# A change to a kernel

A Trainium2 kernel in raw Bass. Each change is traced through the code before it is run; then its result is given, and at the end why.

## The inputs

From the reference program:

~~~python
D_MODEL = 1024
BATCH = 1
SEQ = 128
DEPTH = 2
DEC_BATCH = 1
DEC_SEQ = 512
PAST_LEN = 128
GRID_W = 64
N_EVEN = (DEPTH + 1) // 2
N_ODD = DEPTH // 2
CHUNK = 128
Q_BLOCK = 128
EPS = 1e-6
RET_HEADS = 8
RET_DK = 64
RET_DV = 128
RET_Q = RET_HEADS * RET_DK
RET_V = RET_HEADS * RET_DV
SSM_D_INNER = 1024
SSM_HEADDIM = 64
SSM_HEADS = SSM_D_INNER // SSM_HEADDIM
SSM_GROUPS = 4
SSM_RATIO = SSM_HEADS // SSM_GROUPS
SSM_STATE = 128
SSM_XBC = SSM_D_INNER + 2 * SSM_GROUPS * SSM_STATE
HYB_IN = 2 * RET_Q + 2 * RET_V + SSM_D_INNER + SSM_XBC + SSM_HEADS
HYB_MIX = RET_V + SSM_D_INNER
ATT_HEADS = 16
ATT_KV_HEADS = 4
ATT_RATIO = ATT_HEADS // ATT_KV_HEADS
ATT_HD = 64
ATT_QKV = (ATT_HEADS + 2 * ATT_KV_HEADS) * ATT_HD
ROT_FREQS = ATT_HD // 4
ROPE_BASE = 10000.0
FFN_HIDDEN = 2816
kernel_name = 'hybrid_retention_ssd_gqa_prefix_dit_step'
~~~

The reference program's inputs, by name, type and shape:

~~~text
x_prompt: float32 [1, 128, 1024]
x_sample: float32 [1, 512, 1024]
state_ret: float32 [1, 1, 2, 8, 64, 128]
state_ssm: float32 [1, 1, 2, 16, 128, 64]
cache_attn_k: float32 [1, 1, 128, 4, 64]
cache_attn_v: float32 [1, 1, 128, 4, 64]
c: float32 [1, 1024]
c_ctx: float32 [1024]
w_mod: float32 [2, 1024, 6144]
b_mod: float32 [2, 6144]
norm_mix: float32 [2, 1024]
norm_ffn: float32 [2, 1024]
ffn_w_up: float32 [2, 1024, 5632]
ffn_conv_w: float32 [2, 3, 5632]
ffn_conv_b: float32 [2, 5632]
ffn_w_down: float32 [2, 2816, 1024]
hyb_w_in: float32 [1, 1024, 6160]
hyb_w_out: float32 [1, 2048, 1024]
ret_log_decay: float32 [1, 2, 8]
ret_gn_gain: float32 [1, 1024]
ssm_conv_w: float32 [1, 3, 2048]
ssm_conv_b: float32 [1, 2048]
ssm_a_log: float32 [1, 2, 16]
ssm_dt_bias: float32 [1, 2, 16]
ssm_d: float32 [1, 2, 16]
ssm_norm_gain: float32 [1, 1024]
attn_w_qkv: float32 [1, 1024, 1536]
attn_q_gain: float32 [1, 64]
attn_k_gain: float32 [1, 64]
attn_w_o: float32 [1, 1024, 1024]
~~~

## The kernel

This version passes the check below. Parts that the changes do not touch are left out, as marked.

~~~python
import concourse.bass as bass
from concourse import mybir
from contextlib import ExitStack
D_MODEL, SEQ, DEC, PAST = 1024, 128, 512, 128
KT = D_MODEL // 128
FFN = 2816
FT = FFN // 128
PARTS = [8, 7, 7]
FIRST = [0, 8, 15]
NCH = 5
TOK = 644
HALF = TOK // 2
# ... lines 13 to 17 left out
AH, AG, AR, AD = 16, 4, 4, 64
EPS = 1e-6
UNIT = 1024
RAW = 4
# ... lines 22 to 25 left out
C_EPS = C_RPOS + 4
# ... lines 27 to 61 left out
def build(nc, a, o):
# ... lines 63 to 65 left out
    ADD, SUB, MUL, MAX, MIN = ALU.add, ALU.subtract, ALU.mult, ALU.max, ALU.min
    class Stage:
        pass
    stages, order = {}, []
    def stage(name, K, M, src, fm=True):
        s = Stage()
        s.name, s.K, s.M, s.src, s.fm = name, K, M, src, fm
        s.u0 = sum(t.M for t in order)
        s.f0 = sum(t.M for t in order if t.fm)
        stages[name] = s
# ... lines 76 to 88 left out
        for n, (first, K) in enumerate(zip(FIRST, PARTS)):
# ... lines 90 to 94 left out
    stage("wo", KT, 8, a["attn_o"])
    ffn_stages(1)
# ... lines 97 to 108 stand in the diff
        def S(name):
            if name not in sems:
                sems[name] = ctx.enter_context(nc.semaphore(name))
            return sems[name]
        def sb(name, shape, dt=F32):
            return ctx.enter_context(nc.sbuf_tensor(name, shape, dt))
        cst = sb("cst", [128, C_ALL])
        ident = cst[:, C_ID:C_ID + 128]
        tri = [cst[:, C_TRIF:C_TRIF + 128], cst[:, C_TRIB:C_TRIB + 128]]
        ones = cst[:, C_ONES:C_ONES + 128]
        eps = cst[:, C_EPS:C_EPS + 1]
        x = sb("x", [128, KT, TOK])
        raw = sb("raw", [128, RAW, UNIT])
# ... lines 122 to 124 left out
        cond_r = sb("cond_r", [128, KT, 128])
# ... lines 126 to 138 left out
        ssq, rs = sb("ssq", [128, TOK]), sb("rs", [128, 2, NCH])
        hf2 = sb("hf2", [128, 2, TOK])
# ... lines 141 to 143 left out
        sq, tn = u_sb, t_sb
# ... lines 145 to 151 left out
        A0 = nc.sbuf_base
# ... lines 153 to 166 left out
        A = Region(A0, A_BYTES)
# ... lines 168 to 170 left out
        bTM = A("bTM", [128, NCH, 512])
        daTM = A("daTM", [128, NCH, 128])
        cum_r = A("cum_r", [128, NCH, 128], F32R)
# ... lines 174 to 185 left out
        Tx = hf2[:, :, 0:640].rearrange("p b (c t) -> p b c t", c=NCH)
        inter = nc.alloc_sbuf_tensor_at("inter", [128, 2, 4, 128], F32, offset=cond_at)
        sout = nc.alloc_sbuf_tensor_at("sout", [128, 2, 2, 4, 64], F32, offset=modrow_at)
# ... lines 189 to 194 stand in the diff
        qkT = A("qkT", [128, 8, TOK])
        kTM, vTM = A("kTM", [128, NCH, 512]), A("vTM", [128, NCH, 1024])
        gT = A("gT", [128, KT, TOK])
# ... lines 198 to 214 left out
        A = Region(A0, A_BYTES)
# ... lines 216 to 237 left out
        A = Region(A0, A_BYTES)
        hid_hi, hid_lo = A("hid_hi", [128, 8, TOK], F32R), A("hid_lo", [128, 8, TOK], F32R)
        ps = ctx.enter_context(nc.psum_tensor("ps", [128, 8, 512], F32))
        def pj(f):
            return ps[:, 2 * (f % 2):2 * (f % 2) + 2, 0:HALF]
        flat = ps[:, :, :].rearrange("p b c -> p (b c)")
        TP = flat[:, 2048:2048 + 640].rearrange("p (c t) -> p c t", c=NCH)
        B6, B7 = flat[:, 3072:3584], flat[:, 3584:4096]
# ... lines 246 to 267 left out
        MA = stages["modA"].M
        def sp_unit(sp, s, r, j):
# ... lines 270 to 277 stand in the diff
            if b >= UNITS:
                return
# ... lines 280 to 286 stand in the diff
                return
            n, i = KOF[b] * 128, b
            dve.wait_ge(S("w_hi"), i + 1 - MA + 4 * j)
            dve.tensor_tensor(w_lo[:, i % 2, 0:n], raw[:, b % RAW, 0:n], w_hi[:, i % 2, 0:n].bitcast(F32),
                              SUB).then_inc(S("w_lo"), 1)
# ... lines 292 to 299 left out
        def pe_unit(pe, s, r, j, X, used=None):
            b, f = s.u0 + r, s.f0 + r
            pe.wait_ge(S("w_lo"), b + 1 - MA + 2 * j)
            if f >= 2 or not isinstance(j, int):
                pe.wait_ge(S(f"pj_read{f % 2}"), f // 2 + j)
            for k in range(s.K):
                last = pe_tile(pe, s, r, k, b, f, X)
                if used and k < s.K - 1:
                    last.then_inc(S(used), 1)
# ... lines 309 to 321 stand in the diff
                    pe_begin(pe, s, r)
                low = None
# ... lines 324 to 330 left out
                if k == s.K - 1:
                    last.then_inc(S("pe_unit"), 1)
        def evac_wait(eng, s, r, j, step=4):
            eng.wait_ge(S("pe_unit"), s.u0 + r + 1 + step * j)
        def tp_read(s, r):
# ... lines 336 to 340 left out
        def tp_free(pe, t):
            pe.wait_ge(S("tp_read"), t)
        def tp_full(eng, t):
            eng.wait_ge(S("tp_full"), t + 1)
        H, HID = (h_hi, h_lo), (hid_hi, hid_lo)
# ... lines 346 to 361 stand in the diff
            slot = q % 2
            pe.wait_ge(S("mod_rows"), q + 1)
            for c in range(4):
                at = COLS0 + 8 * q + 2 * c
                last = pe.matmul(B7[:, at:at + 2], modrow[:, slot, c * 128:(c + 1) * 128],
                                 cst[:, C_COMB:C_COMB + 2], start=True, stop=True)
            last.then_inc(S("mod_cols"), 1)
        def pe_modA(pe):
# ... lines 370 to 381 stand in the diff
            if q >= 2:
# ... lines 383 to 394 stand in the diff
            act_split(act, MA)
        ALL_MODS = modT[:, :, :, :].rearrange("p l m g -> p (l m) g")
        ALL_BIAS = bmod[:, :, :].rearrange("p l m -> p (l m)")
        QA = 8
# ... lines 399 to 404 left out
        def sp_half(sp, i):
            for k in range(2):
                h = 2 * i + k
                if h >= 2:
                    sp.wait_ge(S("mod_mac"), 2 * (h - 1))
                sp.dma_start(mrawA[:, k, :], a["w_modB"][i:i + 1, :, k * 512:(k + 1) * 512].rearrange("a p n -> (a p) n")
                             ).then_inc(S(f"ld_half{k}"), 16)
        def sp_mod(sp, m):
            if m >= 4 * QA + 2:
                sp.wait_ge(S("mod_mac"), 4 * (m - 1))
            sp.dma_start(mrawB[:, m % 2, :], a["w_modB"][m:m + 1].rearrange("a p n -> (a p) n")).then_inc(S(f"ld_mod{m % 2}"), 16)
        def dve_mod_unit(dve, i):
            q, r = i // 4, i % 4
            for k in range(2):
                if i < 4 * QA:
                    w = mrawA[:, k, :]
                    dve.wait_ge(S(f"ld_half{k}"), 16 * (i + 1))
                else:
                    w = mrawB[:, i % 2, k * 512:(k + 1) * 512]
                    dve.wait_ge(S(f"ld_mod{i % 2}"), 16 * ((i - 4 * QA) // 2 + 1))
                for g in range(2):
                    n = 4 * i + 2 * k + g
                    c, acc = csil[:, 2 * r + k, g:g + 1], macc(q)[:, g, :]
                    if r == 0 and k == 0:
                        ins = dve.tensor_scalar(acc, w, c, None, MUL)
                    else:
                        dve.wait_ge(S("mod_mac"), n - 1)
                        ins = dve.scalar_tensor_tensor(acc, w, c, acc, MUL, ADD)
                    ins.then_inc(S("mod_mac"), 1)
            if r == 3:
                flip = flipA if q < QA else flipB
                if q:
                    dve.wait_ge(S("mod_part"), q)
                for g in range(2):
                    dve.wait_ge(S("mod_mac"), 4 * i + 3 + g)
                    dve.transpose(flip[:, 512 * g:512 * g + 512], macc(q)[:, g, :]).then_inc(S("mod_flip"), 1)
                dve.wait_ge(S("mod_flip"), 2 * q + 2)
                dve.tensor_reduce(part[:, q, :, :], flip[:, :].rearrange("p (g b c) -> p g b c", g=2, c=32), AX.X, ADD
                                  ).then_inc(S("mod_part"), 1)
# ... lines 444 to 450 left out
        def dve_mod(dve, name, cols):
# ... lines 452 to 459 left out
            else:
                src = B7[:, COLS0 + 2 * t0:COLS0 + 2 * t1].rearrange("p (m g) -> p m g", g=2)
                dve.tensor_tensor(ALL_MODS[:, t0:t1, :], src,
                                  ALL_BIAS[:, t0:t1].unsqueeze(2).to_broadcast([128, t1 - t0, 2]), ADD).then_inc(S("mod"), 1)
# ... lines 464 to 473 left out
        NORMS = ["norm00", "normS", "norm01", "norm10", "norm11"]
        APPLIED = ["norm00", "normS", "retT", "norm01", "norm10", "norm11"]
# ... lines 476 to 485 stand in the diff
            if name in WIDE and k == KT - 1:
                act.wait_ge(S("sq_add"), SQ0[name] + k - 1)
                if ready_a:
                    act.wait_ge(*ready_a)
                act.activation(sq[:, 1, half(0)], src_k[:, half(0)], ACT.Square).then_inc(S("sq_a"), 1)
                if ready:
                    act.wait_ge(*ready)
                act.activation(sq[:, 1, half(1)], src_k[:, half(1)], ACT.Square).then_inc(S("sq"), 1)
# ... lines 494 to 498 left out
            act.activation(sq[:, k % 2, :], src_k, ACT.Square).then_inc(S("sq"), 1)
        def dve_add_square(dve, name, k):
            n = SQ0[name] + k
            dve.wait_ge(S("sq"), KT * NORMS.index(name) + k + 1)
            if n:
                dve.wait_ge(S("sq_add"), n)
            if k == 0:
                dve.tensor_copy(ssq[:, :], sq[:, 0, :]).then_inc(S("sq_add"), 1)
            else:
                dve.tensor_tensor(ssq[:, :], ssq[:, :], sq[:, k % 2, :], ADD).then_inc(S("sq_add"), 1)
        MS = flat[:, 2048 + 640:2048 + 640 + NCH]
        def pe_ms(pe, name, use):
            pe.wait_ge(S("sq_add"), SQ0[name] + KT)
            tp_free(pe, use)
            for c in range(NCH):
                last = pe.matmul(MS[:, c:c + 1], ssq[:, chunk(c)], ones[:, 0:1], start=True, stop=True)
            last.then_inc(S("ms"), 1)
        def pe_wide(pe, name):
# ... lines 517 to 542 stand in the diff
        def act_warm(act):
# ... lines 544 to 553 stand in the diff
        GROUPS = ((PROMPT, 0), (SAMPLE, 128))
        def dve_apply(dve, name, src, scale, shift, hook=None):
            n0, wide = KT * APPLIED.index(name), name in WIDE
            def scaled(k):
                d = k
                if k == 0 and n0:
                    dve.wait_ge(S("h_hi"), n0)
# ... lines 561 to 567 stand in the diff
                dve.wait_ge(S("h_hi"), n0 + k + 1)
                for (c0, c1), at in GROUPS:
                    hi = h_hi[:, k, c0:c1].bitcast(F32)
                    if shift is None:
                        ins = dve.tensor_tensor(h_lo[:, k, c0:c1], tn[:, k % 2, c0:c1], hi, SUB)
# ... lines 573 to 597 stand in the diff
                    hi = h_hi[:, k, c0:c1]
                    if shift is None:
                        ins = act.activation(hi, tn[:, k % 2, c0:c1], ACT.Copy)
# ... lines 601 to 607 left out
        def act_conv_in(act, s, r, j, cw):
# ... lines 609 to 611 left out
            act.activation(two(u_sb[:, r % 2, :]), pj(s.f0 + r), ACT.Copy).then_inc(S("cv_u"), 1)
            act.activation(two(t_sb[:, r % 2, :]), pj(s.f0 + r), ACT.Identity, bias=cw[:, r + 4 * j, 3:4] if isinstance(j, int) else cw[:, ds(r + 4 * j, 1), 3],
                           scale=cw[:, r + 4 * j, 1:2] if isinstance(j, int) else cw[:, ds(r + 4 * j, 1), 1]).then_inc(tp_read(s, r), 1)
# ... lines 615 to 632 left out
        def pe_T(pe, name, i, src, ready):
            pe.wait_ge(*ready)
            tp_free(pe, tp_base[name] + i)
            for c in range(NCH):
                last = pe.transpose(TP[:, c, :], src[:, chunk(c)], ident)
            last.then_inc(S("tp_full"), 1)
        def dve_T(dve, name, i, dst):
            tp_full(dve, tpf_base[name] + i)
            dve.tensor_copy(dst, TP).then_inc(S("tp_read"), 1)
        PIECES = [(0, 0, 0, 128, 0), (1, 0, 130, HALF, 130), (1, 1, 0, 320, HALF)]
        def dve_residual(dve, s, r, gate, first=False):
# ... lines 644 to 650 left out
            ins.then_inc(tp_read(s, r), 1)
        def act_out_stage(act, s, norm=None):
            for r in range(s.M):
# ... lines 654 to 656 left out
                if norm:
                    f = s.f0 + r
                    act_square(act, norm, r, x[:, r, :], (tp_read(s, r), f // 2 + 1), (S("res_a"), WIDE.index(norm) if r == s.M - 1 else 0))
# ... lines 660 to 671 stand in the diff
                if not norm or r < s.M - 1:
                    dve_split(dve, s.u0 + r + 2)
                else:
                    dve_add_square(dve, norm, r - 1)
                dve_residual(dve, s, r, gate, norm and r == s.M - 1)
                if units is not None:
                    dve_mod_unit(dve, units + r)
                dve_late(dve, s, r)
                if r in hooks:
                    hooks[r]()
                if norm and 0 < r < s.M - 1:
                    dve_add_square(dve, norm, r - 1)
# ... lines 684 to 753 left out
        def act_dt(act):
# ... lines 755 to 763 left out
            act.activation(sT[:, 0, :], da2[:, :], ACT.Ln, bias=1.0).then_inc(S("da_e"), 1)
        def dve_dt(dve):
# ... lines 766 to 768 left out
            def step(ins):
                n[0] += 1
                ins.then_inc(S("da"), 1)
                dve.wait_ge(S("da"), n[0])
            dve.wait_ge(tp_read(s, 0), s.f0 // 2 + 1)
# ... lines 774 to 778 left out
            step(dve.scalar_tensor_tensor(sT[:, 1, :], sT[:, 1, :], -1.0, da2[:, :], ADD, SUB))
            step(dve.tensor_tensor(da1[:, :], da1[:, :], sT[:, 0, :], ADD))
            step(dve.tensor_tensor(da1[:, :], da1[:, :], sT[:, 1, :], SUB))
# ... lines 782 to 788 stand in the diff
            return ("Y0", 0) if p == 0 else ("Y", p - 1)
        def tp_at(use):
            return tp_base[use[0]] + use[1]
# ... lines 792 to 795 left out
        def pe_bT(pe, r):
            pe_T(pe, BT[r][0], BT[r][1], bcT[:, r, :], (S("silu"), 9 + r))
        def pe_G(pe, g):
# ... lines 799 to 802 left out
            last.then_inc(S("tp_full"), 1)
        def pe_cum(pe):
            pe.wait_ge(S("tp_read"), tp_base["da"] + 1)
            for c in range(NCH):
# ... lines 807 to 844 stand in the diff
                ins = act.activation(etot[:, k, 1, :], TOT[:, 4 - k, 1, :], ACT.Exp)
# ... lines 846 to 861 stand in the diff
                        dst = sT[:, r % 2, :]
                    else:
# ... lines 864 to 872 stand in the diff
            dve.tensor_scalar(ncum[:, :, :, :], CUM, -1.0, None, MUL)
            dve.tensor_copy(wdt[:, :, :, :], TOT).then_inc(S("cum_c"), 1)
            dve.wait_ge(S("cum_c"), 1)
            dve.tensor_tensor(wdt[:, :, :, :], wdt[:, :, :, :], CUM, SUB).then_inc(S("cum_d"), 1)
# ... lines 877 to 883 stand in the diff
                for r in range(8):
# ... lines 885 to 899 stand in the diff
        LOADS = ((0, 0), (0, 1), None, (1, 0), (1, 1))
        def load_bank(n):
            return flat[:, 512 * (n % 2):512 * (n % 2) + 512].rearrange("p (c t) -> p c t", c=4)
        def pe_decay(pe, p, i):
# ... lines 904 to 907 left out
            def pick(r, d):
                row = 32 * d + 2 * p + r
# ... lines 910 to 921 left out
        def act_decay(act, p, i):
# ... lines 923 to 926 left out
            for b in range(4):
                (r, d), c = (LOADS[i], b) if LOADS[i] else ((b // 2, b % 2), 4)
                ins = act.activation(E[2 * (p % 2) + r][:, d, c, :], load_bank(n)[:, b, :], ACT.Exp,
                                     bias=ncum[:, c, d, 2 * p + r:2 * p + r + 1])
# ... lines 931 to 952 left out
        def pe_out(pe, p, chunks):
# ... lines 954 to 966 left out
            if chunks[-1] == NCH - 1:
                last.then_inc(S("tp_full"), 1)
        def pe_ssd(pe):
# ... lines 970 to 976 stand in the diff
                if p < PAIRS:
# ... lines 978 to 992 left out
        def act_ssd(act):
            act.wait_ge(S("cum_d"), 2)
            act_G(act, 1)
            for p in range(PAIRS + 1):
                if p < PAIRS:
                    g, at = p // 2, 2 * (p % 2)
# ... lines 999 to 1018 left out
        def dve_ssd(dve):
            dve.wait_ge(S("ld_s0"), 16)
            for p in range(PAIRS):
# ... lines 1022 to 1045 left out
                for d in range(2):
                    dve.tensor_tensor(inter[:, d, :, :].rearrange("p c (h v) -> p c h v", h=2),
                                      ITP[:, :, d, :].rearrange("p c (h v) -> p c h v", h=2),
                                      ecum[:, 1:5, d, hs].unsqueeze(3).to_broadcast([128, 4, 2, 64]), MUL).then_inc(S("ssd_sc"), 1)
                dve.wait_ge(S("ssd_v"), 5 * p + 5)
                for d in range(2):
                    dve.wait_ge(S("ssd_sc"), 2 * p + d + 1)
                    if d:
                        dve.wait_ge(S("ssd_t"), 2 * p + 1)
# ... lines 1055 to 1061 stand in the diff
                xh = xs_chunks(p).rearrange("p c (h v) -> p c h v", h=2)
                def scaled(out, by):
                    pool.tensor_tensor(out.rearrange("p c (h v) -> p c h v", h=2), xh, by, MUL).then_inc(S("ssd_v"), 1)
# ... lines 1065 to 1070 left out
                for d in range(2):
                    at = 32 * d + 2 * p
# ... lines 1073 to 1154 left out
        def act_last_g(act):
# ... lines 1156 to 1158 left out
            act.activation(two(gT[:, 7, :]), pj(s.f0 + 7), ACT.Silu).then_inc(tp_read(s, 7), 1)
        def dve_ret_in(dve):
            for n, name in enumerate(("qk", "v", "g")):
                s = stages[name]
                for r in range(7 if name == "g" else 8):
# ... lines 1164 to 1167 left out
                    elif 4 <= i < 12:
                        dve_T(dve, "v", i - 4, vTM[:, :, (i - 4) * 128:(i - 3) * 128])
                    if name == "qk" and r == 2:
                        dve_rstd(dve, "normS")
# ... lines 1172 to 1178 stand in the diff
                for h in range(RH):
                    last = act.activation(m[:, h, :], cst[:, at:at + 128], ACT.Exp, scale=lrow[:, d * 8 + h:d * 8 + h + 1])
# ... lines 1181 to 1183 left out
            act.activation(rtot[:, :, :], lpair[:, :, :], ACT.Exp, scale=128.0).then_inc(S("ret_set"), 1)
# ... lines 1185 to 1191 left out
        def pe_ret(pe):
            all_read(pe, stages["wo_ssm"].f0 + 8)
            pe.wait_ge(S("tp_read"), tp_base["normS"] + 1)
# ... lines 1195 to 1229 left out
        def act_ret(act):
# ... lines 1231 to 1233 left out
            with act.Fori(0, 4) as p:
                for d in range(2):
                    for e in range(2):
                        act.activation(kw[:, d, :, 64 * e:64 * e + 64], kTM[:, :, ds(p * 128 + 64 * e, 64)], ACT.Copy,
                                       scale=rdec[:, 2 + d, ds(2 * p + e + 8 * d, 1)]).then_inc(S("ret_kw"), 1)
# ... lines 1239 to 1363 left out
        def act_flip(act, n):
# ... lines 1365 to 1370 left out
            else:
                for e in range(2):
                    for half in range(2):
                        to = K2h[64 * half:64 * half + 64, 2 * n + e, :, :]
# ... lines 1375 to 1377 left out
        def dve_flip(dve, n):
# ... lines 1379 to 1385 left out
            else:
                for e in range(2):
                    for half in range(2):
                        to = K2l[64 * half:64 * half + 64, 2 * n + e, :, :]
# ... lines 1390 to 1460 left out
                    dve.tensor_copy(vtok[:, :, (i - 2) * 128:(i - 1) * 128], TP).then_inc(S("tp_read"), 1)
# ... lines 1462 to 1473 left out
        PART_OF = ((0, 2), (2, 3), (3, 4), (4, 5))
# ... lines 1475 to 1483 left out
        def pe_att(pe):
            t0 = tp_base["att"]
            def scores(n):
                g, c, r = place(n)
                b0, b1 = blocks(c)
# ... lines 1489 to 1507 left out
            def values(u, part):
                g, c, _ = place(AR * u)
                b0, b1 = blocks(c)
                p0, p1 = PART_OF[part]
# ... lines 1512 to 1585 left out
        def dve_att(dve):
# ... lines 1587 to 1590 left out
            def share(u):
                dve.wait_ge(S("at_e"), AR * u + AR)
                at = AR * (u % 2)
# ... lines 1594 to 1600 left out
                dve.tensor_copy(PT[:, u % 2, 0:nb, r, :], TP[:, 0:nb, :]).then_inc(S("tp_read"), 1)
# ... lines 1602 to 1633 left out
        def pool_att(pool):
            for u in range(N_ATT // AR):
                at = AR * (u % 2)
# ... lines 1637 to 1639 left out
                pool.tensor_tensor(dg[:, u % 2, :, :], ident.unsqueeze(1).to_broadcast([128, AR, 128]),
                                   prs[:, at:at + AR].unsqueeze(2).to_broadcast([128, AR, 128]), MUL).then_inc(S("at_d"), 1)
        def gate(l, part):
            return lambda k, g: modcol(l, part, k, g)
        def gain(l, w):
            return lambda k, g: gains[:, l, w, k, g:g + 1]
        N_SMALL = 9
        block = ctx.enter_context(nc.Block())
# ... lines 1648 to 1665 stand in the diff
            for s in order[1:]:
                if s.name == "xs":
                    for r in range(8):
                        sp_unit(sp, s, r, 0)
                        if r == 1:
                            for t, src in small:
                                sp.dma_start(t, src).then_inc(S("ld_small"), 16)
                    continue
                if s.name == "bc":
                    sp.dma_start(s0[:, :, :, :], a["s_ssm"]).then_inc(S("ld_s0"), 16)
                if s.name in ("z", "qk", "v", "g", "wo_ssm", "wo_ret") or s.name[:3] in ("up0", "dn0"):
                    for r in range(s.M):
                        sp_unit(sp, s, r, 0)
                        b = s.u0 + r - stages["qk"].u0
                        if b - 3 == i and i < 4 * QA:
                            if i == 0:
                                sp.wait_ge(S("ssd_t"), SH)
                            sp_half(sp, i)
                            i += 1
                        late = s.u0 + r - 4
# ... lines 1686 to 1698 stand in the diff
                    sp.dma_start(kpast[:, :, :], a["k_past"]).then_inc(S("ld_kpast"), 16)
                    sp.wait_ge(S("hid_ready"), FT)
                    sp.dma_start(vpast[:, :], a["v_past"]).then_inc(S("ld_vpast"), 16)
# ... lines 1702 to 1713 left out
            sp.dma_start(o["y"], x[:, :, :]).then_inc(S("st_y"), 16)
            sp.wait_ge(S("st_y"), 16)
# ... lines 1716 to 1756 left out
        def _(dve):
# ... lines 1758 to 1769 left out
            dve_z(dve)
            dve_ret_in(dve)
# ... lines 1772 to 1778 stand in the diff
            dve_out_stage(dve, stages["wo_ret"], gate(0, 2), "norm01", None, {4: lambda: dve_mod(dve, "modC", MA // 4 + 2)})
            dve_rstd(dve, "norm01")
            dve_apply(dve, "norm01", x, gain(0, 1), gate(0, 3), lambda: dve_split(dve, stages["wo_ret"].u0 + 9))
# ... lines 1782 to 1803 left out
        def _(pe):
# ... lines 1805 to 1809 left out
            pe_stage(pe, stages["wo_ssm"], H, hready("normS"), {2: lambda: pe_mod_sum(pe, 0, 2)})
            pe_ret(pe)
# ... lines 1812 to 1829 stand in the diff
                pe_stage(pe, stages[f"dn1{n}"], HID, ("hid_ready", s.p0))
# ... lines 1831 to 1843 left out
def kernel(x_prompt, x_sample, state_ret, state_ssm, cache_attn_k, cache_attn_v, c, c_ctx,
# ... lines 1845 to 1851 left out
    A = {}
# ... lines 1853 to 1865 left out
    for at in range(0, 128, 32):
# ... lines 1867 to 1879 left out
    for at in range(0, 128, 64):
# ... lines 1881 to 1899 left out
    ins, arrays = {}, {}
# ... lines 1901 to 1903 left out
        ins[name] = nc.dram_tensor(f"in_{name}", v.shape, f, kind="ExternalInput").ap()
# ... lines 1905 to 1914 left out
~~~

## The check

Each version is built for the chip and then run in the instruction-level simulator with its race detector on. The run must end, and the outputs must be finite and agree with the reference within bounds. A version can fail by a data race, a semaphore race, a deadlock, NaN or inf, wrong values, a read of memory that it has not written, or a refusal by the build. The simulator fills memory that was never written with NaN and refuses most reads of bytes that still belong to an earlier tile.

## Change 1, to the kernel above

~~~diff
--- before.py
+++ after.py
@@ -97,12 +97,12 @@
     KOF = [s.K for s in order for _ in range(s.M)]
     UNITS = len(KOF)
     tp_base, tpf_base, n, full = {}, {}, 0, 0
-    for name, uses in (("norm00", 1), ("xs", 8), ("da", 1), ("b0", 1), ("cumT", 1), ("b", 3), ("G01", 2), ("G2", 1),
+    for name, uses in (("norm00", 1), ("da", 1), ("xs", 8), ("b", 4), ("G01", 2), ("G2", 1),
                        ("Y0", 1), ("G3", 1), ("Y", 7), ("k", 4), ("v", 8), ("normS", 1), ("retT", 8), ("norm01", 1),
                        ("norm10", 1), ("qkv", 12), ("att", AG * NCH * AR), ("norm11", 1)):
         tp_base[name], tpf_base[name] = n, full
         n += uses
-        full += 0 if name in ("norm00", "norm01", "norm10", "norm11") else uses
+        full += uses
     ctx = ExitStack()
     with ctx:
         sems = {}
@@ -189,6 +189,7 @@
         W = Region(early, A0 + A_BYTES - early)
         daT, da1, da2 = W("daT", [128, TOK]), hf2[:, 0, :], hf2[:, 1, :]
         sT = W("sT", [128, 2, TOK])
+        modw = nc.alloc_sbuf_tensor_at("modw", [128, 16 - RAW, UNIT], F32, offset=A0)
         mrawA = nc.alloc_sbuf_tensor_at("mrawA", [128, 2, 512], F32, offset=cond_at)
         maccA = nc.alloc_sbuf_tensor_at("maccA", [128, 2, 512], F32, offset=modrow_at)
         A = Region(mark, A0 + A_BYTES - mark)
@@ -270,8 +271,8 @@
             b = s.u0 + r
             if b >= MA + RAW or not isinstance(j, int) or j:
                 sp.wait_ge(S("w_lo"), b - RAW + 1 - MA + 4 * j)
-            elif b >= RAW:
-                sp.wait_ge(S("pe_unit"), b - RAW + 1)
+            else:
+                sp.wait_ge(S("pe_unit"), b - MA + 1)
             sp.dma_start(raw[:, b % RAW, 0:s.K * 128],
                          s.src[ds(r + 4 * j, 1)].rearrange("a p n -> (a p) n")).then_inc(S(f"w_in{b % RAW}"), 16)
         def act_split(act, b, j=0):
@@ -280,7 +281,7 @@
             n, i = KOF[b] * 128, b
             if i >= MA + 2:
                 act.wait_ge(S("pe_unit"), b - 1 + 4 * j)
-            act.wait_ge(S(f"w_in{b % RAW}"), 16 * (b // RAW + 1) + 16 * j)
+            act.wait_ge(S(f"w_in{b % RAW}"), 16 * ((b - MA) // RAW + 2) + 16 * j)
             act.activation(w_hi[:, i % 2, 0:n], raw[:, b % RAW, 0:n], ACT.Copy).then_inc(S("w_hi"), 1)
         def dve_split(dve, b, j=0):
             if b >= UNITS:
@@ -309,13 +310,15 @@
             last.then_inc(S("pe_unit"), 1)
         SKEW = ((0, 0), (1, 0), (0, 1), (1, 1), (0, 2), (0, 3), (1, 2), (0, 4), (0, 5), (1, 3), (0, 6), (0, 7),
                 (1, 4), (1, 5), (1, 6), (1, 7))
+        LATER = ((0, 0), (0, 1), (0, 2), (0, 3), (1, 0), (1, 1), (1, 2), (0, 4), (0, 5), (1, 3), (1, 4), (0, 6), (0, 7),
+                 (1, 5), (1, 6), (1, 7))
         def pe_begin(pe, s, r):
             b, f = s.u0 + r, s.f0 + r
             pe.wait_ge(S("w_lo"), b + 1 - MA)
             if f >= 2:
                 pe.wait_ge(S(f"pj_read{f % 2}"), f // 2)
         def pe_first(pe, units, X, ready):
-            steps = SKEW if len(units) == 2 else [(0, k) for k in range(units[0][0].K)]
+            steps = (LATER if units[0][0].name == "wo_ssm" else SKEW) if len(units) == 2 else [(0, k) for k in range(units[0][0].K)]
             for n, k in steps:
                 s, r = units[n]
                 if k == 0:
@@ -346,16 +349,19 @@
         def rows_at(q):
             return flat[:, 1024 + 512 * (q % 2):1536 + 512 * (q % 2)]
         COLS0 = 320
+        def sp_modA(sp, m):
+            to, done = (raw[:, m, :], S(f"w_in{m}")) if m < RAW else (modw[:, m - RAW, :], S(f"ld_modA{m}"))
+            sp.dma_start(to, a["w_modA"][m:m + 1].rearrange("a p n -> (a p) n")).then_inc(done, 16)
         def pe_mod_unit(pe, m):
             q, r = m // 4, m % 4
-            b = stages["modA"].u0 + m
-            pe.wait_ge(S(f"w_in{b % RAW}"), 16 * (b // RAW + 1))
+            w = raw[:, m, :] if m < RAW else modw[:, m - RAW, :]
+            pe.wait_ge(S(f"w_in{m}") if m < RAW else S(f"ld_modA{m}"), 16)
             if r == 0 and q >= 2:
                 pe.wait_ge(S("mod_rows"), q - 1)
             for k in range(2):
                 kk = 2 * r + k
                 row = 32 * (kk % 4)
-                last = pe.matmul(rows_at(q)[row:row + 32, :], cond_r[:, kk, 0:32], raw[:, b % RAW, k * 512:(k + 1) * 512],
+                last = pe.matmul(rows_at(q)[row:row + 32, :], cond_r[:, kk, 0:32], w[:, k * 512:(k + 1) * 512],
                                  start=(kk < 4), stop=(kk >= 4))
             last.then_inc(S("pe_unit"), 1)
         def pe_mod_cols(pe, q):
@@ -370,12 +376,14 @@
             pe.wait_ge(S("cond"), 2)
             for m in range(MA):
                 pe_mod_unit(pe, m)
-                if m == 5:
+                if m == 6:
                     pe.wait_ge(S("ld_cst"), 16)
-                if m % 4 == 1 and m > 4:
+                if m % 4 == 2 and m > 4:
                     pe_mod_cols(pe, m // 4 - 1)
-                if m == 10:
+                if m == 11:
                     pe_wide(pe, "norm00")
+                if m == 13:
+                    pe_spread(pe, "norm00")
             pe_mod_cols(pe, MA // 4 - 1)
         def act_rows(act, q):
             act.wait_ge(S("pe_unit"), 4 * q + 4)
@@ -383,12 +391,14 @@
                 act.wait_ge(S("mod_cols"), q - 1)
             act.activation(modrow[:, q % 2, :], rows_at(q), ACT.Copy).then_inc(S("mod_rows"), 1)
         def act_modA(act):
-            act.wait_ge(S("ld_x"), 16)
             for k in range(KT):
+                act.wait_ge(S(f"ld_x{k}"), 16)
                 act_square(act, "norm00", k, x[:, k, :])
-                if k in (1, 5):
+                if k in (1, 6):
                     act_rows(act, k // 4)
-            act.wait_ge(S("ld_cst"), 16)
+                if k == 6:
+                    act.wait_ge(S("ld_cst"), 16)
+                    act_warm(act)
             act_root(act, "norm00")
             act_rows(act, 2)
             act_rows(act, 3)
@@ -476,10 +486,11 @@
         WIDE = [p for p in NORMS if p != "normS"]
         STEP0, SQ0, TN0 = {}, {}, {}
         for p in NORMS:
-            STEP0[p] = sum(2 if q in WIDE else 1 for q in NORMS[:NORMS.index(p)])
+            STEP0[p] = NORMS.index(p)
             SQ0[p] = sum(KT - 1 if q in WIDE else KT for q in NORMS[:NORMS.index(p)])
             TN0[p] = sum(KT for q in NORMS[:NORMS.index(p)])
-        rbc = hf2[:, 0, :]
+        QC = TOK // 4
+        MSQ, rq = B6[:, 0:QC], hf2[:, 0, 0:QC]
         def half(hh):
             return slice(hh * HALF, (hh + 1) * HALF)
         def act_square(act, name, k, src_k, ready=None, ready_a=None):
@@ -517,26 +528,31 @@
             i = NORMS.index(name)
             tp_free(pe, tp_base[name])
             pe.wait_ge(S("sq_add"), SQ0[name] + KT - 1)
-            for hh in range(2):
-                pe.matmul(ps[:, 4 + hh, 0:HALF], ones, ssq[:, half(hh)], start=True, stop=False)
-            for hh in range(2):
-                if hh == 0:
+            for q in range(4):
+                pe.matmul(MSQ[32 * q:32 * q + 32, :], ones[:, 0:32], ssq[:, QC * q:QC * q + QC], start=True, stop=False)
+            for q in range(4):
+                if q == 0:
                     pe.wait_ge(S("sq_a"), WIDE.index(name) + 1)
-                else:
+                elif q == 2:
                     pe.wait_ge(S("sq"), KT * (i + 1))
-                pe.matmul(ps[:, 4 + hh, 0:HALF], ones, sq[:, 1, half(hh)], start=False, stop=True).then_inc(S("ms"), 1)
+                last = pe.matmul(MSQ[32 * q:32 * q + 32, :], ones[:, 0:32], sq[:, 1, QC * q:QC * q + QC], start=False, stop=True)
+            last.then_inc(S("ms"), 1)
         def pe_spread(pe, name):
             pe.wait_ge(S("rstd"), STEP0[name] + 1)
             tp_free(pe, tp_base[name])
+            if name in WIDE:
+                for q, c0, c1 in ((0, 0, QC), (1, QC, 2 * QC), (2, 2 * QC, 3 * QC), (3, 3 * QC, 512), (3, 512, TOK)):
+                    last = pe.matmul(flat[:, 2048 + c0:2048 + c1], ident[:, 32 * q:32 * q + 1].to_broadcast([128, 128]),
+                                     rq[:, c0 - QC * q:c1 - QC * q], start=True, stop=True)
+                last.then_inc(S("tp_full"), 1)
+                return
             for c in range(NCH):
                 last = pe.matmul(TP[:, c, :], rs[:, 1, c:c + 1].to_broadcast([128, 128]), ident, start=True, stop=True)
             last.then_inc(S("tp_full"), 1)
         def act_root(act, name):
             if name in WIDE:
-                for hh in range(2):
-                    act.wait_ge(S("ms"), STEP0[name] + hh + 1)
-                    act.activation(rbc[:, half(hh)], ps[:, 4 + hh, 0:HALF], ACT.Sqrt, bias=eps,
-                                   scale=1.0 / D_MODEL).then_inc(S("root"), 1)
+                act.wait_ge(S("ms"), STEP0[name] + 1)
+                act.activation(rq, MSQ, ACT.Sqrt, bias=eps, scale=1.0 / D_MODEL).then_inc(S("root"), 1)
                 return
             act.wait_ge(S("ms"), STEP0[name] + 1)
             act.activation(rs[:, 0, :], MS, ACT.Sqrt, bias=eps, scale=1.0 / D_MODEL).then_inc(S("root"), 1)
@@ -544,10 +560,8 @@
             act.activation(warm[:, :], eps, ACT.Sqrt)
         def dve_rstd(dve, name):
             if name in WIDE:
-                for hh in range(2):
-                    dve.wait_ge(S("root"), STEP0[name] + hh + 1)
-                    dve.reciprocal(rbc[:, half(hh)], rbc[:, half(hh)]).then_inc(S("rstd"), 1)
-                dve.wait_ge(S("rstd"), STEP0[name] + 2)
+                dve.wait_ge(S("root"), STEP0[name] + 1)
+                dve.reciprocal(rq, rq).then_inc(S("rstd"), 1)
                 return
             dve.wait_ge(S("root"), STEP0[name] + 1)
             dve.reciprocal(rs[:, 1, :], rs[:, 0, :]).then_inc(S("rstd"), 1)
@@ -561,7 +575,8 @@
                 if d >= 2:
                     dve.wait_ge(S("h_ready"), n0 + k - 2 + 1)
                 for (c0, c1), at in GROUPS:
-                    by = rbc[:, c0:c1] if wide else flat[:, 2048 + at:2048 + at + c1 - c0]
+                    p0 = 2048 + (c0 if wide else at)
+                    by = flat[:, p0:p0 + c1 - c0]
                     ins = dve.scalar_tensor_tensor(tn[:, d % 2, c0:c1], src[:, k, c0:c1], scale(k, int(at > 0)), by, MUL, MUL)
                 ins.then_inc(S("tn"), 1)
             def low(k):
@@ -573,25 +588,23 @@
                     else:
                         ins = dve.scalar_tensor_tensor(h_lo[:, k, c0:c1], tn[:, k % 2, c0:c1], shift(k, int(at > 0)), hi, ADD, SUB)
                 ins.then_inc(S("h_ready"), 1)
-            if not wide:
-                tp_full(dve, tpf_base[name])
+            tp_full(dve, tpf_base[name])
             for k in range(KT + 1):
                 if k < KT:
                     scaled(k)
-                if k == KT and hook and not wide:
-                    hook()
                 if k:
                     low(k - 1)
+                if k == 4 and hook and not wide:
+                    hook()
                 if k == 1 and hook and wide:
                     hook()
             dve.memset(ssq[:, 0:1], 0.0).then_inc(S("tp_read"), 1)
         def act_apply(act, name, scale=None, shift=None, hook=None, used=None):
             wide = name in WIDE
             for k in range(KT):
-                if used and k == KT - 1:
+                if used and k == 4:
                     hook()
-                    hook = None
-                elif used:
+                elif used and k < 4:
                     act.wait_ge(S(used), k + 1)
                 act.wait_ge(S("tn"), TN0[name] + k + 1)
                 for g, ((c0, c1), at) in enumerate(GROUPS):
@@ -660,12 +673,12 @@
                     if r == s.M - 2:
                         act_warm(act)
         LATE = [("wo_ret", r) for r in range(7)]
-        for n, k in enumerate((8, 8, 4)):
+        for n, k in enumerate((8, 8, 5)):
             LATE += [(f"up0{n}", r) for r in range(1, 2 * PARTS[n], 2)] + [(f"dn0{n}", r) for r in range(k)]
-        assert len(LATE) == 81 - 4 * QA
+        assert len(LATE) == 82 - 4 * QA
         def dve_late(dve, s, r):
             if (s.name, r) in LATE:
-                dve_mod_unit(dve, 4 * QA - 1 + LATE.index((s.name, r)))
+                dve_mod_unit(dve, 4 * QA - 2 + LATE.index((s.name, r)))
         def dve_out_stage(dve, s, gate, norm=None, units=None, hooks={}):
             all_read(dve, s.f0)
             for r in range(s.M):
@@ -782,7 +795,9 @@
             dve.wait_ge(S("set"), 6)
             step(dve.tensor_scalar(daT[:, :], da1[:, :], dtp[:, 2:3], None, MUL))
             assert n[0] == 7
-        BT = [("b0", 0), ("b", 0), ("b", 1), ("b", 2)]
+        BT = [("b", r) for r in range(4)]
+        CUMT = ((slice(0, 4), B7[0:64, 0:512].rearrange("p (c t) -> p c t", c=4)),
+                (slice(4, 5), B6[0:64, 320:448].rearrange("p (c t) -> p c t", c=1)))
         GU = [("G01", 0), ("G01", 1), ("G2", 0), ("G3", 0)]
         CUM, TOT = B6[:, 0:160].rearrange("p (c d h) -> p c d h", c=NCH, d=2), B6[:, 160:320].rearrange("p (c d h) -> p c d h", c=NCH, d=2)
         def yuse(p):
@@ -807,38 +822,36 @@
                 for d in range(2):
                     pe.matmul(CUM[:, c, d, :], tri[d], daTM[:, c, 64 + 32 * d:64 + 32 * d + SH], start=True, stop=True)
             pe.matmul(TOT, ones, daTM[:, :, 64:128].rearrange("p c (d h) -> p c d h", d=2)[:, :, :, 0:SH],
-                      start=True, stop=True).then_inc(S("cum"), 1)
-            tp_free(pe, tp_base["cumT"])
+                      start=True, stop=True)
             for c in range(NCH):
                 for d in range(2):
-                    last = pe.matmul(TP[32 * d:32 * d + 32, c, :], daTM[:, c, 64 + 32 * d:96 + 32 * d], tri[d],
+                    last = pe.matmul(CUMT[c // 4][1][32 * d:32 * d + 32, c % 4, :], daTM[:, c, 64 + 32 * d:96 + 32 * d], tri[d],
                                      start=True, stop=True)
-            last.then_inc(S("tp_full"), 1)
+            last.then_inc(S("cumT"), 1)
         def pe_ssd_in(pe):
             xs_, bc = stages["xs"], stages["bc"]
             pe_first(pe, ((stages["dt"], 0), (xs_, 0)), H, hready("norm00"))
             for r in range(1, 8):
                 pe_unit(pe, xs_, r, 0, H)
-                if r >= 2:
+                if r == 1:
+                    pe_T(pe, "da", 0, daT[:, :], (S("da"), 7))
+                else:
                     pe_T(pe, "xs", r - 2, sT[:, r % 2, :], (S("silu"), r - 1))
+                if r == 3:
+                    pe_cum(pe)
             for r in range(8):
                 pe_unit(pe, bc, r, 0, H)
                 if r < 2:
                     pe_T(pe, "xs", 6 + r, sT[:, r, :], (S("silu"), 7 + r))
-                elif r == 2:
-                    pe_T(pe, "da", 0, daT[:, :], (S("da"), 7))
-                    pe_bT(pe, 0)
-                elif r == 3:
-                    pe_cum(pe)
-                elif r < 7:
-                    pe_bT(pe, r - 3)
-                if r >= 6:
+                elif r < 6:
+                    pe_bT(pe, r - 2)
+                else:
                     pe_G(pe, r - 6)
         def act_G(act, g):
             tp_full(act, tpf_at(GU[g]))
             act.activation(bcT[:, g, 0:640].rearrange("p (c t) -> p c t", c=NCH), TP, ACT.Copy).then_inc(S("tp_read"), 1)
         def act_cum(act):
-            act.wait_ge(S("cum"), 1)
+            act.wait_ge(S("cumT"), 1)
             act.activation(ecum[:, :, :, :], CUM, ACT.Exp)
             act.activation(etot[:, :, 0, :], TOT[:, 1:4, 0, :], ACT.Exp)
             for k in range(3):
@@ -846,16 +859,20 @@
             ins.then_inc(S("cum_e"), 1)
             act.wait_ge(S("cum_d"), 1)
             act.activation(wdt[:, :, :, :], wdt[:, :, :, :], ACT.Exp).then_inc(S("cum_e"), 1)
-            tp_full(act, tpf_base["cumT"])
-            act.activation(cum_r[0:64, :, :], TP[0:64, :, :], ACT.Copy).then_inc(S("cum_e"), 1)
+            for cs, part_ in CUMT:
+                ins = act.activation(cum_r[0:64, cs, :], part_, ACT.Copy)
+            ins.then_inc(S("cum_e"), 1)
         def act_ssd_in(act):
             for name in ("xs", "bc"):
                 s = stages[name]
                 for r in range(8):
                     c = s.c0 + r
                     evac_wait(act, s, r, 0)
-                    act_split(act, s.u0 + r + 2)
+                    if name == "xs" or r < 7:
+                        act_split(act, s.u0 + r + 2)
                     act_conv_in(act, s, r, 0, sconv[:, c - r:c - r + 8, :])
+                    if name == "bc" and r == 7:
+                        act_split(act, s.u0 + r + 2)
                     if name == "xs":
                         if r >= 2:
                             act.wait_ge(S("tp_full"), tpf_base["xs"] + r - 1)
@@ -864,9 +881,9 @@
                         dst = bcT[:, r, :]
                     act.wait_ge(S("cv_done"), c + 1)
                     act.activation(dst, t_sb[:, r % 2, :], ACT.Silu).then_inc(S("silu"), 1)
-                    if name == "bc" and r == 3:
+                    if name == "xs" and r == 3:
                         act_cum(act)
-                    if name == "bc" and r == 7:
+                    if name == "bc" and r == 6:
                         act_G(act, 0)
         def dve_cum(dve):
             dve.wait_ge(S("cum_e"), 1)
@@ -877,7 +894,9 @@
             dve.wait_ge(S("cum_e"), 3)
             dve.tensor_tensor(wdt[:, :, :, :], wdt[:, :, :, :],
                               daTM[:, :, 0:64].rearrange("p c (d h) -> p c d h", d=2)[:, :, :, 0:SH], MUL).then_inc(S("cum_d"), 1)
-            dve.tensor_tensor(cum_r[64:128, :, :], TP[0:64, :, :], cum_r[0:64, :, :].bitcast(F32), SUB).then_inc(S("tp_read"), 1)
+            for cs, part_ in CUMT:
+                ins = dve.tensor_tensor(cum_r[64:128, cs, :], part_, cum_r[0:64, cs, :].bitcast(F32), SUB)
+            ins.then_inc(S("cum_lo"), 1)
         def dve_ssd_in(dve):
             for name in ("xs", "bc"):
                 s = stages[name]
@@ -885,15 +904,15 @@
                     dve_split(dve, s.u0 + r + 2)
                     dve_conv(dve, s, r, 0, sconv[:, s.c0:s.c0 + 8, :])
                     i = s.c0 + r - 2
-                    if 0 <= i < 8:
+                    if i == -1:
+                        dve_T(dve, "da", 0, daTM[:, :, :])
+                    elif 0 <= i < 8:
                         dve_T(dve, "xs", i, xs_chunks(i))
-                    elif name == "bc" and r == 3:
+                    elif 8 <= i < 12:
+                        q = i - 8
+                        dve_T(dve, BT[q][0], BT[q][1], bTM[:, :, q * 128:(q + 1) * 128])
+                    if i == 2:
                         dve_cum(dve)
-                    elif name == "bc" and 2 <= r < 7:
-                        if r == 2:
-                            dve_T(dve, "da", 0, daTM[:, :, :])
-                        q = max(r - 3, 0)
-                        dve_T(dve, BT[q][0], BT[q][1], bTM[:, :, q * 128:(q + 1) * 128])
         KVP = flat[:, 1024:2048].rearrange("p (s d v) -> p s d v", s=4, d=2)
         ITP = flat[:, 3072:4096].rearrange("p (c d v) -> p c d v", c=4, d=2)
         PAIRS = SH // 2
@@ -970,7 +989,7 @@
             all_read(pe, stages["bc"].f0 + 8)
             pe.wait_ge(S("cum_e"), 3)
             pe.wait_ge(S("cum_d"), 2)
-            pe.wait_ge(S("tp_read"), tp_base["cumT"] + 1)
+            pe.wait_ge(S("cum_lo"), 1)
             pe.wait_ge(S("set"), 4)
             pe.wait_ge(S("ld_s0"), 16)
             for p in range(PAIRS + 1):
@@ -1055,7 +1074,7 @@
                     dve.tensor_tensor(Tx[:, p % 2, 1:5, :], Tx[:, p % 2, 1:5, :], inter[:, d, :, :], ADD).then_inc(S("ssd_t"), 1)
                 weigh(1)
         def pool_ssd(pool):
-            pool.wait_ge(S("tp_read"), tp_base["cumT"] + 1)
+            pool.wait_ge(S("tp_read"), tp_base["xs"] + 8)
             pool.wait_ge(S("cum_d"), 2)
             pool.wait_ge(S("set"), 6)
             for p in range(PAIRS):
@@ -1172,7 +1191,8 @@
                     if n + r == 0:
                         dve.wait_ge(S("st_ssm0"), 32)
                         dve.wait_ge(S("st_ssm1"), 32)
-                    dve_mod_unit(dve, 8 * n + r)
+                    if 8 * n + r < 22:
+                        dve_mod_unit(dve, 8 * n + r)
         def act_ret_setup(act):
             act.wait_ge(S("pe_unit"), stages["wo_ssm"].u0 + 8)
             for d, (m, at) in enumerate(((mTf, C_IJF), (mTb, C_IJB))):
@@ -1648,18 +1668,18 @@
         @block.sync
         def _(sp):
             sp.dma_start(cond[:, :, :], a["cond"]).then_inc(S("ld_cond"), 16)
-            modA = stages["modA"]
             small = [(ssmgain[:, :], a["ssm_gain"]), (gngain[:, :], a["gn_gain"]), (fconv[:, :, :, :], a["ffn_conv"]), (sconv[:, :, :], a["ssm_conv"]),
                      (dtp[:, 0:2], a["dt_params"]), (lpair[:, :, :], a["decay_pair"]),
                      (lrow[:, :], a["decay"].partition_broadcast(128)), (drow[:, :, :], a["ssm_d"].partition_broadcast(128)),
                      (qkgain[:, :, :], a["qk_gain"].partition_broadcast(128))]
             assert len(small) == N_SMALL
             for u in range(MA):
-                sp_unit(sp, modA, u, 0)
-                if u == 3:
-                    sp.dma_start(x[:, :, :], a["x"]).then_inc(S("ld_x"), 16)
+                sp_modA(sp, u)
+                if 1 <= u < 1 + KT:
+                    sp.dma_start(x[:, u - 1, :], a["x"][:, u - 1, :]).then_inc(S(f"ld_x{u - 1}"), 16)
+                if u == 4:
                     sp.dma_start(cst[:, :], a["consts"]).then_inc(S("ld_cst"), 16)
-                if u == 6:
+                if u == 10:
                     sp.dma_start(bmod[:, :, :], a["b_mod"]).then_inc(S("ld_bias"), 16)
                     sp.dma_start(norms[:, :, :, :], a["norms"]).then_inc(S("ld_bias"), 16)
             m, i = 4 * QA, 0
@@ -1686,13 +1706,14 @@
                         if late == stages["wo_ret"].u0:
                             sp.wait_ge(S("ret_y"), RH)
                             sp.wait_ge(S("ret_kv"), 4)
-                        for t, rt in LATE[1:]:
+                        for t, rt in LATE[2:]:
                             if stages[t].u0 + rt == late:
                                 sp_mod(sp, m)
                                 m += 1
                     continue
                 if s.name == "kv":
-                    assert m == 80
+                    sp_mod(sp, m)
+                    assert m == 79
                     sp.wait_ge(S("mod_part"), 20)
                     sp.wait_ge(S("h_ready"), KT * (APPLIED.index("retT") + 1))
                     sp.dma_start(rope[:, :, :, :], a["rope"]).then_inc(S("ld_rope"), 16)
@@ -1772,7 +1793,7 @@
             dve.wait_ge(S("mod_part"), 5)
             dve_apply(dve, "normS", xsy, lambda k, g: ssmgain[:, k:k + 1], None, lambda: dve_split(dve, stages["g"].u0 + 9))
             dve_mod(dve, "modB", MA // 4 + 1)
-            dve_out_stage(dve, stages["wo_ssm"], gate(0, 2), None, 23)
+            dve_out_stage(dve, stages["wo_ssm"], gate(0, 2), None, 22)
             dve_ret_setup(dve)
             dve_ret(dve)
             dve_ret_out(dve)
@@ -1812,18 +1833,21 @@
             pe_ret_out(pe)
             pe_stage(pe, stages["wo_ret"], H, hready("retT"), {4: lambda: pe_mod_sum(pe, 2, 8)})
             pe_wide(pe, "norm01")
+            pe_spread(pe, "norm01")
             for n in range(3):
                 s = stages[f"up0{n}"]
                 pe_stage(pe, s, H, hready("norm01") if n == 0 else None)
                 pe_stage(pe, stages[f"dn0{n}"], HID, ("hid_ready", s.p0),
                          {6: lambda: pe_mod_sum(pe, 8, 20)} if n == 2 else None)
             pe_wide(pe, "norm10")
+            pe_spread(pe, "norm10")
             pe_qkv(pe)
             pe_att(pe)
             pe.wait_ge(S("at_empty"), 1)
             pe.wait_ge(S("at_lo"), NCH * AG)
             pe_stage(pe, stages["wo"], H)
             pe_wide(pe, "norm11")
+            pe_spread(pe, "norm11")
             for n in range(3):
                 s = stages[f"up1{n}"]
                 pe_stage(pe, s, H, hready("norm11") if n == 0 else None)
~~~

### Trace

**Step 1. Hunks in order.**
- Line 97: TP use table. "da" moves ahead of "xs", "b0" and "cumT" go, "b" becomes 4, and every use counts in tpf_base.
- 189: new `modw`, 12 units of 4 KiB at A0.
- 270/280: `sp_unit` and `act_split` counts for raw and w_in.
- 309: step order `LATER` for wo_ssm.
- 346/370/383: modA loads through raw and modw; per-tile ld_x; moved rows, columns and norm.
- 476/517/544/561/573: wide norms use MSQ (bank 6) and rq, and PE spreads into banks 4-5.
- 660/1172/1686/1772: LATE and modulation unit numbering.
- 782/807: cumT moves from TP to B7 and B6[320:448]; semaphores cumT and cum_lo.
- 807/846/864/885: da transpose, pe_cum, act_cum and dve_cum move from "bc" into "xs".
- 970/1055: waits on cum_lo and on tp_read.
- 1648/1812: SP load order and `pe_spread` calls.

**Step 2. TP counters.** Bases are norm00=0, da=1, xs=2, b=10, for both tables. Is each full produced? `pe_spread` for a WIDE name ends with `last.then_inc(S("tp_full"), 1)`, so norm00 gives 1, da gives 2 and xs 0 gives 3. The final `dve.memset(...)` of `dve_apply` gives tp_read 1. The counts match.

**Step 3. modA loads.** Units 0-3 bring w_in0..3 to 16 each. dt is b=16, slot 0: `act_split` waits 16*((16-16)//4+2)=32, the second load of that slot. xs3, b=20, waits 48. For b=16, `sp_unit` waits pe_unit >= 1, so modA unit 0 has been read; for b=19 it waits 4. From b=20, w_lo >= 1. These hold. Whether a setup instruction writes under modw lies in left-out lines.

**Step 4. Norm arithmetic.** QC=161. MSQ[32q:32q+32] accumulates ssq and then the last square, with one start per quadrant of bank 6. The Trainium skill's PSUM page puts the zero region at bank times written quadrant, so four starts do not disturb one another. The spread uses `ident[:, 32 * q:32 * q + 1].to_broadcast([128, 128])`, which selects row 32q of rq. The pieces are 0:161, 161:322, 322:483, 483:512 and 512:644; none crosses the bank edge at 512, and the rq slices are 0:29 and 29:161 for the last two. `dve_apply` takes one PSUM input. Values and operands are legal.

**Step 5. modA order.** PE m=6 runs columns 0 and needs mod_rows 1, from ACT k=1, which needs pe_unit 4. ACT k=6 runs rows 1, needing pe_unit 8. PE m=8 needs mod_rows 1. PE m=11 runs pe_wide, and m=13 runs pe_spread, needing rstd from ACT root and DVE. ACT rows 2 then needs pe_unit 12, already reached. PE and ACT agree; the place of DVE's rstd against its modA read is in left-out lines.

**Step 6. Modulation counts.** LATE is 7+16+15+12=50=82-32. Units 0..21 run in ret_in, 22..29 in wo_ssm and 30..79 in LATE. SP's LATE[2:] has 48 entries; the last needs dn02 r=8, which does not occur for M=8, so m goes 32 to 79 and the extra `sp_mod(sp, m)` before `assert m == 79` covers it. The assertions agree.

**Step 7. The xs stage.** xs.u0=17. From `0 <= i < 8` served by xs r=2..7 and bc r=0,1, matching PE's `pe_T(pe, "xs", r - 2, ...)` and `6 + r`, xs has c0=0 and bc has c0=8.

PE: xs1, T da; xs2, T xs0; xs3, T xs1, `pe_cum`. `pe_cum` needs tp_read 2, which DVE gives at r=1 through `if i == -1`.

ACT r=0: evac, split b=19, conv_in, silu. r=2: split b=21, wait tp_full 3. r=3: split b=22, conv_in, wait tp_full 4, silu 4, then `if name == "xs" and r == 3: act_cum(act)`.

DVE r=2: split b=21, conv, T xs0. r=3: split b=22, conv, i=1, T xs1. `if i == 2: dve_cum(dve)` is met at r=4, not at r=3. Can ACT's act_cum and DVE's dve_cum still meet?

**Step 8. Follow the two queues.** ACT in act_cum at r=3 waits cumT 1, which PE delivers. It does the exponentials and increments cum_e to 1, then issues `act.wait_ge(S("cum_d"), 1)`. The only first increment of cum_d is the `tensor_tensor(wdt, wdt, CUM, SUB)` inside dve_cum.

DVE at r=4 begins with `dve_split(dve, s.u0 + r + 2)`, b=23, which waits w_hi >= 23+1-16=8. The w_hi increments come from act_split in unit order, b=16 being the first, so the eighth is act_split(23). ACT issues that as `act_split(act, s.u0 + r + 2)` at r=4, after act_cum of r=3 returns.

So ACT waits for cum_d from DVE's r=4, and DVE waits for w_hi from ACT's r=4. Could another path give w_hi 8? The splits are issued with explicit b; dt, xs0 and xs1 precede the loop, and r=0..3 give b=19..22, which is seven in all. No. Even past the split, dve_conv for r=4 works on u_sb and t_sb, which ACT's conv_in of r=4 fills.

In the old code both calls stood at bc r==3, after the splits of the same r; there ACT's split for that r preceded act_cum, so the pair met. The move puts them one unit apart.

**Step 9. PE and others.** PE can run xs4 and xs5 (b=21, 22) at most; xs6 needs w_lo for b=23. PE cannot release either engine, and neither SP nor Pool increments cum_d or w_hi in the printed lines.

**Step 10. Remaining places, briefly.** CUMT: ACT and DVE reads of banks 6 and 7 are separated by cum_e and cum_d, and `pe_ssd` waits cum_lo before writing ITP there. B7's modA columns have been read before norm00's apply, well before pe_cum. `pool_ssd` waits tp_read 10, the end of xs. In `act_apply` the hook is no longer set to None; the line after it is left out.

**Step 11. Weighing.** The cycle of steps 7-8 is fixed by program order on two engines and holds on every schedule. It is met early, in the xs stage of the first layer, before any output. The unseen points, memory under modw and DVE's modA order, are only possible, and the second would also be a hang. The forecast is that the run stops with ACT waiting on cum_d and DVE on w_hi.

Verdict before the run: it deadlocks (chance of passing: 4 in 100).

### Result

The version deadlocked.

~~~text
DeadlockException: Deadlock detected!
simulate(): machine quiescent with 30 timeline(s) still parked — deadlock:
  core 0 I-1102: parked on SemWait { wait: SyncWait { sync_type: semaphore, id: 168, ant_name: Some("cum_d"), wait_mode: sem_ge_imm, wait_value: Some(1), wait_reg: None }, receive_overhead_ns: 8 }
  core 0 I-176: parked on SemWait { wait: SyncWait { sync_type: semaphore, id: 129, ant_name: Some("w_lo"), wait_mode: sem_ge_imm, wait_value: Some(8), wait_reg: None }, receive_overhead_ns: 0 }
  core 0 I-3989: parked on SemWait { wait: SyncWait { sync_type: semaphore, id: 156, ant_name: Some("w_hi"), wait_mode: sem_ge_imm, wait_value: Some(8), wait_reg: None }, receive_overhead_ns: 7 }
[cut]
~~~

## Trying a fix

Step 8 found this fault. I-1102 waiting for `cum_d` 1 is ACT inside `act_cum`, I-3989 waiting for `w_hi` 8 is DVE's `dve_split` of b=23, and I-176 waiting for `w_lo` 8 is a follower. The remaining lines are cut.

~~~diff
--- before.py
+++ after.py
@@ -912,5 +912,5 @@
                         q = i - 8
                         dve_T(dve, BT[q][0], BT[q][1], bTM[:, :, q * 128:(q + 1) * 128])
-                    if i == 2:
+                    if i == 1:
                         dve_cum(dve)
         KVP = flat[:, 1024:2048].rearrange("p (s d v) -> p s d v", s=4, d=2)
~~~

With `dve_cum` at i=1, DVE enters it after the split, convolution and `dve_T` of xs unit 3, none of which needs ACT's unit 4. PE has passed the da transpose, so `cumT`, `cum_e` and `cum_d` can advance in turn. No count or memory size changes. The remaining risk is a later fault hidden by the stop, such as the `act_apply` hook or a region in left-out lines; a pass is likelier than not. Chance of passing: 77 in 100.

The patched version passed the check.

The pass confirms that pairing `dve_cum` with `act_cum` in xs unit 3 ends the deadlock and that no second fault shows in the simulator; the version was not run on a chip. The patch cures the cycle by changing the number in one condition. It gives up running DVE's unit 4 split and convolution ahead of its half of the exchange. No single hunk of the change was tested alone. The body of `dve_conv` is left out, so that the convolution of xs unit 3 needs nothing from ACT's unit 4 rests on the pass and not on printed lines.

## Why change 1 failed

The Trainium skill's PSUM page says that the ScalarE and VectorE queues are strict FIFO. So a wait on one engine can be met only if the other engine's increment does not stand behind a wait that the first engine must release later. Here DVE's first `cum_d` increment stood behind its own wait for `w_hi` 8, and ACT's eighth `w_hi` increment stood behind its own wait for `cum_d` 1. Before the change both calls stood at bc r == 3, after that trip's splits, which protected them.

A chip would hang too: the Trainium skill's page on debugging hangs names unsatisfiable semaphore waits as a cause.

The trace in hindsight. The trace's forecast was right, and steps 7 and 8 decided it. Step 9's "at most" holds, though its xs6 wait is never reached: PE should stop after xs5's unit, at `pe_T` of xs3, which needs `tp_read` 5 from DVE's unit 4.

Left-out lines carried the end of step 3 (memory under `modw`), the end of step 5 (DVE's place) and parts of step 10; M=8 for dn02 in step 6 is also unprinted. ACT's park in the xs stage shows that step 5's order did not hang, and the build got past `assert m == 79`, which agrees with M=8. The deadlock left the `act_apply` hook open; the patched version keeps its lines and those of `modw`, and passed.

Step 10's bank 6 order holds in the patched version too: `cum_e` 1, `cum_d` 1 and `cum_e` 3 still separate ACT's reads from DVE's.

To carry over. When a handshake between engines is moved, check that no wait standing before one engine's half needs, directly or through a third engine, an increment that stands behind the other engine's wait for that half. In a loop, writing down each engine's trip number for its half shows this.
